# Two-layer transformer with convolution, differential attention and expert-choice routing

A Trainium2 kernel in raw Bass, and a series of changes to it. Each change is traced through the code, then its result is given.

The kernel runs two layers over 640 tokens, held as five tiles of 128 rows, and then a final normalisation. Weights stream through the six slots of `ring` on the sync queue, the tensor queue transposes and multiplies into the eight banks of `ps`, and the scalar and vector queues empty those banks. The gpsimd queue loads the rows of `x_all` and computes the inverse square roots in `rstd` and `o_rstd`. Each queue is its own instruction stream, and semaphores wrapped in `Signal` order them: `at(layer, n)` turns a per-layer count into an absolute one by adding `layer * per_layer` and multiplying by `unit`.

## The inputs

The reference program's inputs, by name, type and shape:

~~~text
x_prompt: float32 [1, 128, 1024]
x_sample: float32 [1, 512, 1024]
c: float32 [1, 1024]
cache_k: float32 [1, 2, 128, 4, 2, 64]
cache_v: float32 [1, 2, 128, 4, 128]
c_ctx: float32 [1024]
norm1_g: float32 [2, 1024]
w_mod: float32 [2, 1024, 6144]
b_mod: float32 [2, 6144]
w_in: float32 [2, 1024, 2560]
conv_w: float32 [2, 31, 512]
conv_b: float32 [2, 512]
conv_ln_g: float32 [2, 512]
conv_ln_b: float32 [2, 512]
lambda_q1: float32 [2, 64]
lambda_k1: float32 [2, 64]
lambda_q2: float32 [2, 64]
lambda_k2: float32 [2, 64]
subln_g: float32 [2, 128]
w_out: float32 [2, 1024, 1024]
norm2_g: float32 [2, 1024]
w_router: float32 [2, 1024, 16]
w_gate: float32 [2, 16, 1024, 1024]
w_up: float32 [2, 16, 1024, 1024]
w_down: float32 [2, 16, 1024, 1024]
final_norm_g: float32 [1024]
~~~

## The kernel

This version passes the check below. Parts that the changes do not touch are left out, as marked.

~~~python
import math
from contextlib import ExitStack
import numpy as np
import concourse.bass as bass
from concourse import mybir
D = 1024
DEPTH = 2
N_CTX, N_LAT, PAST = 128, 512, 128
N_TOK = N_CTX + N_LAT
H, HD = 4, 64
VD = 2 * HD
D_CONV, TAPS = 512, 31
GRID_W = 64
ROPE_BASE, ROPE_AXIS = 10000.0, HD // 2
EXPERTS, D_EXP = 16, 1024
CAP_CTX, CAP_LAT = 2 * N_CTX // EXPERTS, 2 * N_LAT // EXPERTS
CAP = CAP_LAT + CAP_CTX
EPS = 1e-6
P = 128
KD = D // P
TILES = N_TOK // P
CH = D_CONV // P
HALO = TAPS // 2
U_LEN = HALO + N_CTX + HALO + N_LAT + HALO
C_LEN = N_CTX + HALO + N_LAT
LAT0 = N_CTX + HALO
BANK = 512
UNIT = KD * BANK
SLOTS = 6
MAP_STEP = BANK + 3 * P
MOD_ORDER = (0, 1, 2, 3, 4, 5, 10, 11, 6, 7, 8, 9)
MOD_FIRST = 4
BLK = BANK // P
HALF = P // 2
STRIP = P // 4
PROJ_ORDER = (0, 1, 3, 2, 4)
BLOCKS = 4 * BLK + TILES
BLOCK_LIST = ((0, 0), (1, 0), (0, 1), (1, 1), (0, 2), (0, 3), (1, 2), (1, 3)) + tuple(
    (i, b) for i in (2, 3) for b in range(BLK))
PROJ_SLOTS = ((0, 1), (2, 3))
MOD_SLOTS = ((2, 3), (1, 0))
UNIT_SLOTS = ((2, 3, 4, 5, 1, 0), (1, 0, 4, 5, 3, 2))
OUT_SLOTS = ((1, 0), (3, 2))
MOD_LIST = ([(0, m) for m in MOD_ORDER] + [(1, m) for m in MOD_ORDER[:MOD_FIRST]],
            [(1, m) for m in MOD_ORDER[MOD_FIRST:]])
MOD_EARLY = (MOD_FIRST, 0)
MOD_BLOCK = 8
MOD_GROUP = 4
MOD_COLS = 2 * MOD_GROUP
ATT = TILES * H
OUT_TILES = (1, 2, 3, 4, 0)
C_BMOD, C_N1, C_N2, C_CB, C_LG, C_LB, C_SUB, C_ALL = 0, 48, 56, 64, 68, 72, 76, 77
class Signal:
    def __init__(self, sem, per_layer, unit=1):
        self.sem, self.per_layer, self.unit = sem, per_layer, unit
    def at(self, layer, n):
        return self.sem, (n + layer * self.per_layer) * self.unit
def build(nc, x_prompt, x_sample, c, cache_k, cache_v, c_ctx, norm1_g, w_mod, b_mod, w_in, conv_w, conv_b,
# ... lines 59 to 62 left out
    ALU, ACT = mybir.AluOpType, mybir.ActivationFunctionType
    AX = mybir.AxisListType.X
    lam_init = [0.8 - 0.6 * math.exp(-0.3 * l) for l in range(DEPTH)]
    ctx = ExitStack()
    with ctx:
        def sb(name, shape, dt=f32):
            return ctx.enter_context(nc.sbuf_tensor(name, shape, dt))
        def signal(name, per_layer=0, unit=1):
            return Signal(ctx.enter_context(nc.semaphore(name)), per_layer, unit)
        x_res = nc.dram_tensor("x_res", (N_TOK, D), f32, kind="Internal").ap()
        x_unit = nc.dram_tensor("x_unit", (N_TOK, D), f32, kind="Internal").ap()
# ... lines 74 to 145 left out
        o_ss = sb("o_ss", [P, 2, H])
        o_rstd = sb("o_rstd", [P, 2, H])
        r_max = sb("r_max", [P, 1])
        r_sum = sb("r_sum", [P, 1])
        r_exp = sb("r_exp", [P, EXPERTS])
        aff = sb("aff", [P, EXPERTS])
        pick_space = qk_flat[0:EXPERTS, 4 * D:4 * D + N_TOK + 3 * CAP]
        aff_t = pick_space[:, 0:N_TOK]
        top_v = pick_space[:, N_TOK:N_TOK + CAP]
        top_f = pick_space[:, N_TOK + CAP:N_TOK + 2 * CAP]
        top_i = pick_space[:, N_TOK + 2 * CAP:N_TOK + 3 * CAP].bitcast(u32)
        row_idx = sb("row_idx", [CAP, EXPERTS], u32)
        gsel = sb("gsel", [CAP, EXPERTS])
        ps = ctx.enter_context(nc.psum_tensor("ps", [P, 8, BANK], f32))
        consts_ready = signal("consts_ready")
        cond_loaded = signal("cond_loaded", unit=16)
        rows_loaded = signal("rows_loaded", unit=16)
        misc_loaded = signal("misc_loaded", unit=16)
        setup_transposed = signal("setup_transposed")
        setup_copied = signal("setup_copied")
        cond_ready = signal("cond_ready")
        lam_summed = signal("lam_summed")
        lam_exped = signal("lam_exped")
        lam_ready = signal("lam_ready")
        par_ready = signal("par_ready")
        past_transposed = signal("past_transposed")
        past_copied = signal("past_copied")
        proj_loaded = [signal(f"proj_loaded{b}", 3 - b, 16) for b in range(2)]
        mod_loaded = [signal(f"mod_loaded{s}", unit=16) for s in range(4)]
        out_loaded = [signal(f"out_loaded{b}", 1, 16) for b in range(2)]
        expert_loaded = [signal(f"expert_loaded{i}", EXPERTS, 16) for i in range(6)]
        expert_used = signal("expert_used", 6 * EXPERTS)
        mod_rows_done = signal("mod_rows_done", len(MOD_LIST[0]))
        mod_rows_copied = signal("mod_rows_copied", len(MOD_LIST[0]) // MOD_GROUP)
        mod_cols_done = signal("mod_cols_done", len(MOD_LIST[0]) // MOD_GROUP)
        mod1_ready = signal("mod1_ready", 1)
        mod2_ready = signal("mod2_ready", 1)
        tile_loaded = [signal(f"tile_loaded{t}", 1, 16) for t in range(TILES)]
        x_loaded = [signal(f"x_loaded{b}", 3 - b, 16) for b in range(2)]
        ssq_ready = signal("ssq_ready", TILES)
        mean_sq_ready = signal("mean_sq_ready", TILES)
        rstd_ready = signal("rstd_ready", TILES)
        x_norm_ready = signal("x_norm_ready", TILES)
        x_transposed = signal("x_transposed", TILES)
        h_lo_ready = signal("h_lo_ready", TILES)
        h_hi_ready = signal("h_hi_ready", TILES)
        halo_zero = signal("halo_zero", 1)
        proj_done = signal("proj_done", BLOCKS)
        proj_copied = signal("proj_copied", BLOCKS)
        glu_ready = signal("glu_ready", CH)
        rope_ready = signal("rope_ready", 2)
        conv_ready = signal("conv_ready", CH)
        keys_transposed = signal("keys_transposed", 1)
        keys_copied = signal("keys_copied", 1)
        cache_stored = signal("cache_stored", 2, 16)
        mean_ready = signal("mean_ready", 1)
        centred = signal("centred", CH)
        squared = signal("squared", CH)
        square_used = signal("square_used", CH)
        conv_std_ready = signal("conv_std_ready", 1)
        conv_normed = signal("conv_normed", CH)
        conv_out_ready = signal("conv_out_ready", 1)
        gate_cols_ready = signal("gate_cols_ready", 1)
        gates_transposed = signal("gates_transposed", 2)
        gates_ready = signal("gates_ready", 2)
        scores_done = signal("scores_done", ATT)
        shared_bank_done = signal("shared_bank_done", ATT - H)
        neg_m_ready = signal("neg_m_ready", ATT)
        probs_ready = signal("probs_ready", ATT)
        a_ready = signal("a_ready", ATT)
        a_transposed = signal("a_transposed", ATT)
        a_col_ready = signal("a_col_ready", ATT)
        pv_done = signal("pv_done", ATT)
        o_copied = signal("o_copied", ATT)
        o_mean_sq_ready = signal("o_mean_sq_ready", TILES)
        o_rstd_ready = signal("o_rstd_ready", TILES)
        o_normed = signal("o_normed", TILES)
        o_transposed = signal("o_transposed", TILES)
        o_mixed = signal("o_mixed", TILES)
        out_done = signal("out_done", TILES)
        out_lo_used = signal("out_lo_used", 1)
# ... lines 227 to 260 left out
        def halves(bank):
            return ps[:, bank, 0:BLK * CAP].rearrange("p (f n) -> p f n", f=BLK)
        def score_rows(s):
            at = 3 * (s % 2) * BANK
            flat = ps[:, :, :].rearrange("p b n -> p (b n)")
            if s < H:
                return flat[:, at:at + 4 * BANK].rearrange("p (m n) -> p m n", m=2)[:, :, 0:N_CTX]
            return flat[:, at:at + 2 * MAP_STEP].rearrange("p (m n) -> p m n", m=2)[:, :, 0:N_TOK]
        def tokens(t):
            return slice(t * P, (t + 1) * P)
        def vec(t):
            return 0 if t == 0 else 1
        def block_no(i, b):
            return BLOCK_LIST.index((i, b))
        def mod_slot(l, u):
            return u if u < MOD_EARLY[l] else MOD_SLOTS[l][u % 2]
        def mod_loads(l, u):
            slots = [mod_slot(j, v) for j in range(DEPTH) for v in range(len(MOD_LIST[j]))]
            n = l * len(MOD_LIST[0]) + u
            return slots[:n + 1].count(slots[n])
        def mod_at(l, n):
            u = n - MOD_BLOCK + MOD_EARLY[l]
            return u if n >= MOD_BLOCK and u < len(MOD_LIST[l]) else None
        def input_rows(t):
            return x_prompt[0] if t == 0 else x_sample[0, (t - 1) * P:t * P, :]
        @block.sync
        def _(sp):
            def rows8(w):
                return w.rearrange("(k p) n -> p k n", p=P)
            def proj_unit(l, i):
                sp.dma_start(ring[:, PROJ_SLOTS[l][i % 2], :].rearrange("p (k n) -> p k n", k=KD),
                             rows8(w_in[l])[:, :, PROJ_ORDER[i] * BANK:(PROJ_ORDER[i] + 1) * BANK])\
                  .then_inc(proj_loaded[i % 2].sem, 16)
            def mod_unit(l, u):
                layer, m = MOD_LIST[l][u]
                sp.dma_start(ring[:, mod_slot(l, u), :].rearrange("p (k n) -> p k n", k=KD),
                             rows8(w_mod[layer])[:, :, m * BANK:(m + 1) * BANK])\
                  .then_inc(mod_loaded[mod_slot(l, u)].sem, 16)
            def out_unit(l, half):
                sp.dma_start(ring[:, OUT_SLOTS[l][half], :].rearrange("p (k n) -> p k n", k=KD // 2),
                             rows8(w_out[l])[:, half * 4:half * 4 + 4, :]).then_inc(out_loaded[half].sem, 16)
            def expert_src(l, e, i):
                w, half = (w_gate, w_up)[i % 2] if i < 4 else w_down, i // 2 if i < 4 else i - 4
                return w[l, e].rearrange("(k p) n -> p k n", p=P)[:, half * 4:half * 4 + 4, :]
            def expert_unit(l, e, i):
                sp.dma_start(ring[:, UNIT_SLOTS[l][i], :].rearrange("p (k n) -> p k n", k=KD // 2), expert_src(l, e, i))\
                  .then_inc(expert_loaded[i].sem, 16)
            sp.dma_start(cond_rows[0:KD, :], c_ctx.rearrange("(k p) -> k p", p=P)).then_inc(cond_loaded.sem, 16)
            sp.dma_start(cond_rows[KD:2 * KD, :], c[0].rearrange("(k p) -> k p", p=P)).then_inc(cond_loaded.sem, 16)
            for l in range(DEPTH):
                first, units = MOD_EARLY[l], len(MOD_LIST[l])
                for u in range(first):
                    mod_unit(l, u)
                for i in range(2):
                    if l == 0:
                        sp.wait_ge(*mod_rows_done.at(l, i + 1))
                    else:
                        sp.wait_ge(*expert_used.at(l - 1, 6 * (EXPERTS - 1) + i + 1))
                    proj_unit(l, i)
                for u in range(first, first + 2):
                    if l == 0:
                        sp.wait_ge(*mod_rows_done.at(l, u - 1))
                    else:
                        sp.wait_ge(*expert_used.at(l - 1, 6 * (EXPERTS - 1) + 5 + u))
                        for t in range(TILES):
                            sp.wait_ge(*tile_loaded[t].at(l, 1))
                    mod_unit(l, u)
                for i in range(2, 4):
                    sp.wait_ge(*proj_done.at(l, block_no(i - 2, BLK - 1) + 1))
                    proj_unit(l, i)
                for n in range(MOD_BLOCK, BLOCKS):
                    u = mod_at(l, n)
                    if u is not None and u + 2 < units:
                        sp.wait_ge(*mod_rows_done.at(l, u + 1))
                        mod_unit(l, u + 2)
                    if n == 3 * BLK - 1:
                        sp.wait_ge(*proj_done.at(l, n + 1))
                        proj_unit(l, 4)
                    if n == 4 * BLK - 1:
                        sp.wait_ge(*proj_done.at(l, n + 1))
                        out_unit(l, 0)
                sp.wait_ge(*proj_done.at(l, BLOCKS))
                out_unit(l, 1)
                for i in range(6):
                    if i < 2:
                        sp.wait_ge(*mod_rows_done.at(l, units - 1 + i))
                    elif i == 2:
                        sp.wait_ge(*pv_done.at(l, ATT))
                        sp.wait_ge(*gates_transposed.at(l, 2))
                        sp.wait_ge(*conv_out_ready.at(l, 1))
                    elif i == 4:
                        sp.wait_ge(*out_lo_used.at(l, 1))
                    elif i == 5:
                        sp.wait_ge(*out_done.at(l, TILES))
                    expert_unit(l, 0, i)
                with sp.Fori(1, EXPERTS) as e:
                    for i in range(6):
                        sp.wait_ge(*expert_used.at(l, e * 6 + (i - 5)))
                        expert_unit(l, e, i)
            for t in range(TILES):
                sp.wait_ge(*y_ready.at(0, t + 1))
                dst = y_prompt[0] if t == 0 else y_sample[0, (t - 1) * P:t * P, :]
                sp.dma_start(dst, x_all[:, t, :]).then_inc(y_stored.sem, 16)
            sp.wait_ge(*y_stored.at(0, TILES))
        @block.tensor
        def _(pe):
# ... lines 367 to 377 left out
            def past_transposes():
                pe.wait_ge(*misc_loaded.at(0, 4 * DEPTH + 3 * DEPTH + 2))
                for l in range(DEPTH):
                    for h in range(H):
                        last = nc.tensor.transpose(ps[:, 1 + 4 * l, tokens(h)], past_k[:, l, tokens(h)], ident[:])
                last.then_inc(past_transposed.sem, 1)
# ... lines 384 to 393 left out
                    last = nc.tensor.matmul(ps[c * STRIP:(c + 1) * STRIP, 6, :], cond_silu[:, k, at:at + STRIP],
                                            w[:, k, :], start=(k < 4 and g == 0),
                                            stop=(k >= 4 and g == MOD_GROUP - 1))
                last.then_inc(mod_rows_done.sem, 1)
            def modulation_cols(l, group):
                pe.wait_ge(*mod_rows_copied.at(l, group + 1))
                for b in range(BLK):
                    col = MOD_COLS * (group * BLK + b)
                    last = nc.tensor.matmul(ps[:, 7, col:col + MOD_COLS], mod_rows[:, tokens(b)], pair_sum[:],
                                            start=True, stop=True)
                last.then_inc(mod_cols_done.sem, 1)
            def block_modulation(l, n):
                u = mod_at(l, n - 1)
                if u is not None and u % MOD_GROUP == MOD_GROUP - 1:
                    modulation_cols(l, u // MOD_GROUP)
                u = mod_at(l, n)
                if u is not None:
                    modulation_rows(l, u)
            def transpose_x(l, t):
                pe.wait_ge(*x_norm_ready.at(l, t + 1))
                if t >= 3:
                    pe.wait_ge(*h_lo_ready.at(l, t - 2))
                    pe.wait_ge(*h_hi_ready.at(l, t - 2))
                for k in range(KD):
                    last = nc.tensor.transpose(ps[:, 2 * (t % 3) + k // 4, tokens(k % 4)],
                                               x_all[:, t, tokens(k)], ident[:])
                last.then_inc(x_transposed.sem, 1)
            for l in range(DEPTH):
                if l == 0:
                    pe.wait_ge(*par_ready.at(0, 1))
                for u in range(MOD_EARLY[l]):
                    modulation_rows(l, u)
                    if u == 1:
                        for t in range(3):
                            transpose_x(l, t)
                if MOD_EARLY[l]:
                    modulation_cols(l, 0)
                for t in range(3 if MOD_EARLY[l] else 0, TILES):
                    transpose_x(l, t)
                pe.wait_ge(*h_lo_ready.at(l, TILES - 1))
                pe.wait_ge(*h_hi_ready.at(l, TILES - 1))
                for n, (i, b) in enumerate(BLOCK_LIST):
                    if b == 0:
                        pe.wait_ge(*proj_loaded[i % 2].at(l, i // 2 + 1))
                    w = ring[:, PROJ_SLOTS[l][i % 2], :].rearrange("p (k n) -> p k n", k=KD)
                    if n >= 3:
                        pe.wait_ge(*proj_copied.at(l, n - 2))
                    for bank, cols in ((1, slice(0, N_CTX)), (0, slice(N_CTX, N_TOK))):
                        if n == 0 and bank == 0:
                            pe.wait_ge(*h_lo_ready.at(l, TILES))
                            pe.wait_ge(*h_hi_ready.at(l, TILES))
                        for k in range(KD):
                            last = nc.tensor.matmul(
                                ps[:, 2 * (n % 3) + bank, 0:cols.stop - cols.start], w[:, k, tokens(b)],
                                mix[:, k, cols], start=(k == 0), stop=(k == KD - 1))
                    last.then_inc(proj_done.sem, 1)
                    block_modulation(l, n)
                def conv_means():
                    pe.wait_ge(*conv_ready.at(l, CH))
                    if l == 0:
                        pe.wait_ge(*past_copied.at(0, 1))
                    for c0, c1, bank in ((LAT0, C_LEN, 1), (0, N_CTX, 3)):
                        for j in range(CH):
                            last = nc.tensor.matmul(ps[:, bank, 0:c1 - c0], ones[:], acc[:, j, c0:c1],
                                                    start=(j == 0), stop=(j == CH - 1))
                    last.then_inc(mean_ready.sem, 1)
                def conv_squares():
                    for j in range(CH):
                        pe.wait_ge(*squared.at(l, j + 1))
                        if j == 0:
                            pe.wait_ge(*centred.at(l, CH))
                        for c0, c1, bank in ((LAT0, C_LEN, 5), (0, N_CTX, 3)):
                            last = nc.tensor.matmul(ps[:, bank, 0:c1 - c0], ones[:], conv_tmp[:, j % 2, c0:c1],
                                                    start=(j == 0), stop=(j == CH - 1))
                        last.then_inc(square_used.sem, 1)
                if l == 0:
                    pe.wait_ge(*proj_copied.at(l, 4 * BLK))
                    past_transposes()
                pe.wait_ge(*proj_loaded[0].at(l, 3))
                w = ring[:, PROJ_SLOTS[l][0], :].rearrange("p (k n) -> p k n", k=KD)
# ... lines 474 to 536 left out
                def o_transposes(t):
                    pe.wait_ge(*o_normed.at(l, t + 1))
                    for h in range(H):
                        last = nc.tensor.transpose(ps[:, 6, tokens(h)], o_tok[:, t % 2, h, :], ident[:])
                    last.then_inc(o_transposed.sem, 1)
# ... lines 542 to 577 left out
                def x2_transposes(i):
                    pe.wait_ge(*unit_row_ready.at(l, i + 1))
                    for k in range(KD):
                        last = nc.tensor.transpose(ps[:, 4 + k // 4, tokens(k % 4)], x_norm[:, tokens(k)], ident[:])
                    last.then_inc(x2_transposed.sem, 1)
# ... lines 583 to 591 left out
                def aff_transpose(i):
                    pe.wait_ge(*aff_ready.at(l, i + 1))
                    if i > 0:
                        pe.wait_ge(*aff_copied.at(l, i))
                    nc.tensor.transpose(ps[0:EXPERTS, 7, 0:P], aff[:], ident[:]).then_inc(aff_transposed.sem, 1)
# ... lines 597 to 637 left out
                def picked_transposes(e):
                    pe.wait_ge(*gathered.at(l, e + 1))
                    for k in range(KD):
                        last = nc.tensor.transpose(ps[:, 6 + k // 4, (k % 4) * CAP:(k % 4 + 1) * CAP],
                                                   picked[:, tokens(k)], ident[0:CAP, 0:CAP])
                    last.then_inc(picked_transposed.sem, 1)
# ... lines 644 to 676 left out
                def result_transposes(e):
                    pe.wait_ge(*picked_scaled.at(l, e + 2))
                    for k in range(KD):
                        if k % BLK == 0:
                            pe.wait_ge(*result_copied.at(l, 2 * e + k // BLK + 1))
                        last = nc.tensor.transpose(ps[0:CAP, 6 + k // BLK, tokens(k % BLK)], result_t[:, k, :], ident[:])
                    last.then_inc(result_back.sem, 1)
                picked_transposes(0)
                with nc.Fori(0, EXPERTS, engines=[mybir.EngineType.PE], hint_back_edge=True) as e:
                    gate_up(e)
                    pe.wait_ge(*result_taken.at(l, e + 1))
                    picked_transposes(e + 1)
                    down(e)
                    result_transposes(e)
        @block.scalar
        def _(act):
            for src, at in ((b_mod, C_BMOD), (norm1_g, C_N1), (norm2_g, C_N2), (conv_b, C_CB),
                            (conv_ln_g, C_LG), (conv_ln_b, C_LB), (subln_g, C_SUB)):
                n = src.shape[1] // P
                act.dma_start(par_rows[at:at + n, :, :], src.rearrange("l (k p) -> k l p", p=P))\
                   .then_inc(rows_loaded.sem, 16)
            act.dma_start(conv_rows, conv_w.rearrange("l t (k p) -> (t k) l p", p=P)).then_inc(rows_loaded.sem, 16)
            act.wait_ge(*consts_ready.at(0, 2))
            act.wait_ge(*setup_transposed.at(0, 1))
            nc.scalar.activation(cond_silu[:, :, MOD_COLS - 2:MOD_COLS].rearrange("p k v -> p v k"),
                                 ps[:, 0, 0:2 * KD].rearrange("p (v k) -> p v k", v=2), ACT.Silu)\
              .then_inc(cond_ready.sem, 1)
            def copy_mod_rows(l, group):
                act.wait_ge(*mod_rows_done.at(l, (group + 1) * MOD_GROUP))
                if l + group > 0:
                    act.wait_ge(*mod_cols_done.at(l, group))
                nc.scalar.activation(mod_rows, ps[:, 6, :], ACT.Copy).then_inc(mod_rows_copied.sem, 1)
            def block_mod_rows(l, n):
                u = mod_at(l, n)
                if u is not None and u % MOD_GROUP == MOD_GROUP - 1:
                    copy_mod_rows(l, u // MOD_GROUP)
            for l in range(DEPTH):
                def square_tile(t):
                    act.wait_ge(*tile_loaded[t].at(l, 1))
                    if t > 0:
                        act.wait_ge(*ssq_ready.at(l, t))
                    nc.scalar.activation(x_tile[:, 1, :], x_all[:, t, :], ACT.Square, accum_out=ssq[:, t:t + 1])\
                      .then_inc(ssq_ready.sem, 1)
                def h_hi(t):
                    act.wait_ge(*x_transposed.at(l, t + 1))
                    if t == 0:
                        act.wait_ge(*mod1_ready.at(l, 1))
                    for k in range(4, KD):
                        last = nc.scalar.activation(mix[:, k, tokens(t)], ps[:, 2 * (t % 3) + 1, tokens(k - 4)],
                                                    ACT.Identity, scale=scale1[:, l, k, vec(t):vec(t) + 1],
                                                    bias=mod[:, l, k, vec(t):vec(t) + 1])
                    last.then_inc(h_hi_ready.sem, 1)
                if MOD_EARLY[l]:
                    for t in range(TILES):
                        square_tile(t)
                    copy_mod_rows(l, 0)
                    for t in range(TILES):
                        h_hi(t)
                else:
                    for t in range(3):
                        square_tile(t)
                    for t in range(TILES):
                        h_hi(t)
                        if t + 3 < TILES:
                            square_tile(t + 3)
                if l == 0:
                    act.wait_ge(*lam_summed.at(0, 1))
                    nc.scalar.activation(lam_e[:], lam_e[:], ACT.Exp).then_inc(lam_exped.sem, 1)
                for n, (i, b) in enumerate(BLOCK_LIST):
                    lat, con = ps[:, 2 * (n % 3), :], ps[:, 2 * (n % 3) + 1, 0:N_CTX]
                    act.wait_ge(*proj_done.at(l, n + 1))
                    if i == 0:
                        if b == 0:
                            act.wait_ge(*halo_zero.at(l, 1))
                        nc.scalar.activation(u[:, b, HALO + LAT0:HALO + LAT0 + N_LAT], lat, ACT.Copy)
                        last = nc.scalar.activation(u[:, b, HALO:HALO + N_CTX], con, ACT.Copy)
                    elif i == 1:
                        if b >= 2:
                            act.wait_ge(*glu_ready.at(l, b - 1))
                        nc.scalar.activation(conv_tmp[:, b % 2, LAT0:C_LEN], lat, ACT.Sigmoid)
# ... lines 757 to 813 left out
                def mix_o(t):
                    act.wait_ge(*o_transposed.at(l, t + 1))
                    nc.scalar.activation(mix[:, CH:KD, tokens(t)], ps[:, 6, :].rearrange("p (h n) -> p h n", h=H),
                                         ACT.Copy, scale=sub_cols[:, l:l + 1]).then_inc(o_mixed.sem, 1)
# ... lines 818 to 854 left out
                    act.dma_start(x_unit[tokens(OUT_TILES[i]), :], x_norm[:]).then_inc(unit_stored.sem, 16)
                def h2_hi(i):
                    v = vec(OUT_TILES[i])
                    act.wait_ge(*x2_transposed.at(l, i + 1))
                    if i > 0:
                        act.wait_ge(*logits_done.at(l, i))
                    for k in range(4, KD):
                        last = nc.scalar.activation(h2_t[:, k, :], ps[:, 5, tokens(k - 4)], ACT.Identity,
                                                    scale=scale2[:, k, v:v + 1], bias=mod[:, l, 3 * KD + k, v:v + 1])
                    last.then_inc(h2_hi_ready.sem, 1)
                def router_exp(i):
                    act.wait_ge(*r_max_ready.at(l, i + 1))
                    nc.scalar.activation(r_exp[:], ps[:, 6, 0:EXPERTS], ACT.Exp, bias=r_max[:],
                                         accum_out=r_sum[:]).then_inc(r_exp_ready.sem, 1)
                unit_rows(0)
                h2_hi(0)
                for i in range(1, TILES - 1):
                    unit_rows(i)
                    router_exp(i - 1)
                    h2_hi(i)
                router_exp(TILES - 2)
                unit_rows(TILES - 1)
                h2_hi(TILES - 1)
                router_exp(TILES - 1)
                with act.Fori(0, EXPERTS) as e:
                    for half in range(2):
                        act.wait_ge(*expert_used.at(l, e * 6 + 3))
                        nc.scalar.activation(silu_g[:, half, :].rearrange("p (f n) -> p f n", f=BLK),
                                             halves(half), ACT.Silu)\
                          .then_inc(silu_ready.sem, 1)
                    for half in range(2):
                        if half == 0:
                            act.wait_ge(*result_lo_done.at(l, e + 1))
                        else:
                            act.wait_ge(*expert_used.at(l, e * 6 + 6))
                        nc.scalar.activation(result_t[:, half * BLK:(half + 1) * BLK, :], halves(4 + half), ACT.Copy)\
                          .then_inc(result_copied.sem, 1)
            for t in range(TILES):
                act.wait_ge(*tile_loaded[t].at(DEPTH, 1))
                if t > 0:
                    act.wait_ge(*ssq_ready.at(DEPTH, t))
                nc.scalar.activation(x_tile[:, 1, :], x_all[:, t, :], ACT.Square, accum_out=ssq[:, t:t + 1])\
                  .then_inc(ssq_ready.sem, 1)
            act.wait_ge(*cache_stored.at(DEPTH - 1, 2))
        @block.vector
        def _(dve):
            steps = [0]
            def step(ins):
                ins.then_inc(dve_step.sem, 1)
                steps[0] += 1
                return steps[0]
            def own(n):
                dve.wait_ge(dve_step.sem, n)
            def setup_columns():
                dve.wait_ge(*consts_ready.at(0, 2))
                nc.vector.tensor_reduce(pair_sum[:], ident[:].rearrange("p (c n) -> p n c", c=4)[:, 0:MOD_COLS, :], AX, ALU.add)
                dve.wait_ge(*setup_transposed.at(0, 2))
                nc.vector.tensor_copy(conv_cols[:].rearrange("p l n -> p (l n)"), ps[:, 7, 0:DEPTH * TAPS * CH])
                nc.vector.tensor_copy(par_cols[:].rearrange("p l n -> p (l n)"),
                                      ps[:, 7, DEPTH * TAPS * CH:DEPTH * (TAPS * CH + C_ALL)])\
                  .then_inc(par_ready.sem, 1)
                dve.wait_ge(*par_ready.at(0, 1))
            def setup_lambda():
                dve.wait_ge(*misc_loaded.at(0, 4 * DEPTH + 3 * DEPTH + 2))
                own(step(nc.vector.tensor_tensor(lam_prod, lam_rows[:, :, 0:4:2, :], lam_rows[:, :, 1:4:2, :], ALU.mult)))
                nc.vector.tensor_reduce(lam_e[:], lam_prod, AX, ALU.add).then_inc(lam_summed.sem, 1)
            def setup_past():
                dve.wait_ge(*past_transposed.at(0, 1))
                for layer in range(DEPTH):
                    last = nc.vector.tensor_copy(past_k_t[:, layer].rearrange("p h n -> p (h n)"),
                                                 ps[:, 1 + 4 * layer, :])
                last.then_inc(past_copied.sem, 1)
            def setup_constants():
                dve.wait_ge(*lam_exped.at(0, 1))
                for l in range(DEPTH):
                    nc.vector.tensor_scalar(neg_lam[:, l:l + 1], lam_e[:, l, 1:2], lam_e[:, l, 0:1], -lam_init[l],
                                            ALU.subtract, ALU.add)
                    last = nc.vector.tensor_scalar(sub_cols[:, l:l + 1], par_cols[:, l, C_SUB:C_SUB + 1],
                                                   1.0 - lam_init[l], None, ALU.mult)
                last.then_inc(setup_copied.sem, 1)
            setup_columns()
            for l in range(DEPTH):
# ... lines 937 to 945 left out
                def gain(dst, layer, q, at):
                    g = par_cols[:, layer, at:at + KD].unsqueeze(2).to_broadcast([P, KD, 2])
                    return nc.vector.scalar_tensor_tensor(dst, mod[:, layer, q * KD:(q + 1) * KD, :], 1.0, g,
                                                          ALU.add, ALU.mult)
                def tile_mean_square(t):
                    dve.wait_ge(*ssq_ready.at(l, t + 1))
                    nc.vector.tensor_scalar(mean_sq[:, t:t + 1], ssq[:, t:t + 1], 1.0 / D, EPS,
                                            ALU.mult, ALU.add).then_inc(mean_sq_ready.sem, 1)
                def normalise(t):
                    dve.wait_ge(*rstd_ready.at(l, t + 1))
                    nc.vector.tensor_scalar(x_all[:, t, :], x_all[:, t, :], rstd[:, t:t + 1], None, ALU.mult)\
                      .then_inc(x_norm_ready.sem, 1)
                def h_lo(t):
                    dve.wait_ge(*x_transposed.at(l, t + 1))
                    v = vec(t)
                    for k in range(4):
                        last = nc.vector.tensor_scalar(mix[:, k, tokens(t)], ps[:, 2 * (t % 3), tokens(k)],
                                                       scale1[:, l, k, v:v + 1], mod[:, l, k, v:v + 1],
                                                       ALU.mult, ALU.add)
                    last.then_inc(h_lo_ready.sem, 1)
                if l > 0:
                    dve.wait_ge(*mod1_ready.at(l, 1))
# ... lines 968 to 984 left out
                def glu(b):
                    dve.wait_ge(*proj_copied.at(l, block_no(1, b) + 1))
                    for ucol, col, n in ((HALO, 0, N_CTX), (HALO + LAT0, LAT0, N_LAT)):
                        dst = u[:, b, ucol:ucol + n]
                        last = nc.vector.tensor_tensor(dst, dst, conv_tmp[:, b % 2, col:col + n], ALU.mult)
                    last.then_inc(glu_ready.sem, 1)
# ... lines 991 to 1062 left out
                def spread_gates():
                    g2 = mod[:, l, 5 * KD:6 * KD, :]
                    nc.vector.tensor_copy(gate2_cols[:, :, 0:CAP_LAT], g2[:, :, 1:2].to_broadcast([P, KD, CAP_LAT]))
                    nc.vector.tensor_copy(gate2_cols[:, :, CAP_LAT:CAP],
                                          g2[:, :, 0:1].to_broadcast([P, KD, CAP_CTX]))\
                      .then_inc(gate_cols_ready.sem, 1)
                def row_max(s):
                    dve.wait_ge(*scores_done.at(l, s + 1))
                    nc.vector.tensor_reduce(neg_m[:, s % 2, :], score_rows(s), AX, ALU.max, negate=True)\
                      .then_inc(neg_m_ready.sem, 1)
                def o_norm(t):
                    b = t % 2
                    own(step(nc.vector.tensor_tensor(o_sq[:], o_tok[:, b], o_tok[:, b], ALU.mult)))
                    own(step(nc.vector.tensor_reduce(o_ss[:, b, :], o_sq[:], AX, ALU.add)))
                    nc.vector.tensor_scalar(o_ss[:, b, :], o_ss[:, b, :], 1.0 / VD, EPS, ALU.mult, ALU.add)\
                      .then_inc(o_mean_sq_ready.sem, 1)
                def o_scale(t):
                    b = t % 2
                    dve.wait_ge(*o_rstd_ready.at(l, t + 1))
                    nc.vector.tensor_tensor(o_tok[:, b], o_tok[:, b],
                                            o_rstd[:, b, :].unsqueeze(2).to_broadcast([P, H, VD]), ALU.mult)\
                      .then_inc(o_normed.sem, 1)
# ... lines 1085 to 1125 left out
                def mean_square(i):
                    dve.wait_ge(*ssq2_ready.at(l, i + 1))
                    nc.vector.tensor_scalar(mean_sq[:, TILES:TILES + 1], ssq[:, TILES:TILES + 1], 1.0 / D, EPS,
                                            ALU.mult, ALU.add).then_inc(mean_sq2_ready.sem, 1)
# ... lines 1130 to 1138 left out
                def router_max(i):
                    dve.wait_ge(*logits_done.at(l, i + 1))
                    nc.vector.tensor_reduce(r_max[:], ps[:, 6, 0:EXPERTS], AX, ALU.max, negate=True)\
                      .then_inc(r_max_ready.sem, 1)
                def affinity(i):
                    dve.wait_ge(*r_exp_ready.at(l, i + 1))
                    own(step(nc.vector.reciprocal(r_sum[:], r_sum[:])))
                    nc.vector.tensor_scalar(aff[:], r_exp[:], r_sum[:], None, ALU.mult).then_inc(aff_ready.sem, 1)
                def take_aff(i):
                    dve.wait_ge(*aff_transposed.at(l, i + 1))
                    nc.vector.tensor_copy(aff_t[:, tokens(OUT_TILES[i])], ps[0:EXPERTS, 7, 0:P])\
                      .then_inc(aff_copied.sem, 1)
                    dve.wait_ge(*aff_copied.at(l, i + 1))
# ... lines 1152 to 1161 left out
                def top_latent(r0, r1):
                    top_rounds(slice(N_CTX, N_TOK), 0, range(r0, r1), CAP_LAT // 8)
# ... lines 1164 to 1214 left out
                def gated_result(e):
                    dve.wait_ge(*result_back.at(l, e + 1))
                    dve.wait_ge(*residual_written[0].at(l, e + 3))
                    nc.vector.scalar_tensor_tensor(added, ps[0:CAP, 6:8, :].rearrange("p b n -> p (b n)"),
                                                   gsel[:, bass.ds(e, 1)], gate2[:], ALU.mult, ALU.mult)\
                      .then_inc(result_taken.sem, 1)
# ... lines 1221 to 1226 left out
            def last_mean_square(t):
                dve.wait_ge(*ssq_ready.at(DEPTH, t + 1))
                nc.vector.tensor_scalar(mean_sq[:, t:t + 1], ssq[:, t:t + 1], 1.0 / D, EPS, ALU.mult, ALU.add)\
                  .then_inc(mean_sq_ready.sem, 1)
            dve.wait_ge(*gain_loaded.at(0, 1))
            last_mean_square(0)
            for t in range(TILES):
                if t + 1 < TILES:
                    last_mean_square(t + 1)
                dve.wait_ge(*rstd_ready.at(DEPTH, t + 1))
                nc.vector.scalar_tensor_tensor(x_all[:, t, :], x_all[:, t, :], rstd[:, t:t + 1], gain_rows,
                                               ALU.mult, ALU.mult).then_inc(y_ready.sem, 1)
        @block.gpsimd
        def _(pool):
            steps = [0]
            def step(ins):
                ins.then_inc(pool_step.sem, 1)
                steps[0] += 1
                return steps[0]
            def own(n):
                pool.wait_ge(pool_step.sem, n)
            def inv_sqrt(dst, src, ready):
                nc.gpsimd.tensor_tensor(dst, src, neg_half[:, 0:src.shape[1]], ALU.pow).then_inc(ready.sem, 1)
# ... lines 1250 to 1256 left out
            def load_x(dst, l, t, loaded):
                src = input_rows(t) if l == 0 else x_res[tokens(t), :]
                pool.dma_start(dst, src).then_inc(loaded.sem, 16)
# ... lines 1260 to 1272 left out
            for l in range(DEPTH):
                for t in range(TILES):
                    load_x(x_all[:, t, :], l, t, tile_loaded[t])
                for t in range(TILES):
                    pool.wait_ge(*mean_sq_ready.at(l, t + 1))
                    inv_sqrt(rstd[:, t:t + 1], mean_sq[:, t:t + 1], rstd_ready)
                for at in (0, HALO + N_CTX, U_LEN - HALO):
                    last = nc.gpsimd.memset(u[:, :, at:at + HALO], 0.0)
# ... lines 1281 to 1287 left out
                def o_inv_sqrt(t):
                    pool.wait_ge(*o_mean_sq_ready.at(l, t + 1))
                    inv_sqrt(o_rstd[:, t % 2, :], o_ss[:, t % 2, :], o_rstd_ready)
# ... lines 1291 to 1330 left out
            for t in range(TILES):
                load_x(x_all[:, t, :], DEPTH, t, tile_loaded[t])
            for t in range(TILES):
                pool.wait_ge(*mean_sq_ready.at(DEPTH, t + 1))
                inv_sqrt(rstd[:, t:t + 1], mean_sq[:, t:t + 1], rstd_ready)
_INS = ['x_prompt', 'x_sample', 'c', 'cache_k', 'cache_v', 'c_ctx', 'norm1_g', 'w_mod', 'b_mod', 'w_in', 'conv_w',
        'conv_b', 'conv_ln_g', 'conv_ln_b', 'lambda_q1', 'lambda_k1', 'lambda_q2', 'lambda_k2', 'subln_g', 'w_out',
        'norm2_g', 'w_router', 'w_gate', 'w_up', 'w_down', 'final_norm_g']
_OUTS = [((1, N_CTX, D), 'float32'), ((1, N_LAT, D), 'float32'), ((1, DEPTH, N_CTX, H, 2, HD), 'float32'),
# ... lines 1340 to 1348 left out
def kernel(**inputs):
# ... lines 1350 to 1357 left out
    for name, a in given.items():
        arrays[f"in_{name}_dram"] = a
        args.append(nc.dram_tensor(f"in_{name}_dram", a.shape, _mybir.dt.from_np(a.dtype), kind="ExternalInput").ap())
    for i, (shape, dtype) in enumerate(_OUTS):
        dt = _mybir.dt.from_np(_np.dtype(dtype))
        args.append(nc.dram_tensor(f"out_{i}_dram", shape, dt, kind="ExternalOutput").ap())
# ... lines 1364 to 1367 left out
~~~

## The check

Each version is built for the chip and then run in the instruction-level simulator with its race detector on. The run must end, and the outputs must be finite and agree with the reference within bounds. A version can fail by a data race (a PSUM bank conflict among them), a semaphore race, a deadlock, NaN or inf, wrong values, a read of memory that it has not written, or a refusal by the build. The simulator fills memory that was never written with NaN and refuses most reads of bytes that still belong to an earlier tile.

## Change 1, to the kernel above

~~~diff
--- before.py
+++ after.py
@@ -430,8 +430,8 @@
                     modulation_cols(l, 0)
                 for t in range(3 if MOD_EARLY[l] else 0, TILES):
                     transpose_x(l, t)
-                pe.wait_ge(*h_lo_ready.at(l, TILES - 1))
-                pe.wait_ge(*h_hi_ready.at(l, TILES - 1))
+                pe.wait_ge(*h_lo_ready.at(l, 1))
+                pe.wait_ge(*h_hi_ready.at(l, 1))
                 for n, (i, b) in enumerate(BLOCK_LIST):
                     if b == 0:
                         pe.wait_ge(*proj_loaded[i % 2].at(l, i // 2 + 1))
~~~

The change lowers the counts that the tensor queue awaits on `h_lo_ready` and `h_hi_ready` before the projection blocks from `TILES - 1` to 1. Two things are to be checked: whether `mix[:, k, 0:N_CTX]` is fully written before block 0's context matmuls read it, and whether `h_hi(3)` has finished reading bank 1 of `ps` before those matmuls write that bank.

`mix[:, k, 0:N_CTX]` holds tile 0's columns alone. `h_lo(0)` writes k 0 to 3, `h_hi(0)` writes k 4 to 7, and each puts its increment on the last of its four instructions. Count 1 on both semaphores therefore covers the context operand, and the first place holds.

`transpose_x` puts tile t in banks `2 * (t % 3) + k // 4`, so tile 3 lies in banks 0 and 1, and `h_hi(3)` reads bank 1 before giving the layer's fourth `h_hi_ready`. Block 0 starts with bank 1 and writes `ps[:, 1, 0:128]`, where tile 3's k = 4 lies. The wait for `TILES` stands only before bank 0. `transpose_x(l, 4)` has already awaited 2, so the new wait for 1 adds nothing. At count 2 the scalar queue still has `h_hi(2)` and `h_hi(3)` to finish while the tensor queue writes bank 1.

The Trainium skill's page "PSUM — Partial Sum Buffer" says that two engines on one bank and quadrant collide without arbitration. The matmul and the read are unordered.

Verdict: it fails with a data race.

Result: the version failed with a data race.

~~~text
PsumBankConflict: PSUM bank conflict (core 0): Activation READ(ps) and the earlier PE WRITE(ps) both use PSUM bank 1, partitions 0-31, and nothing orders them: the earlier instruction is PE instruction #87 and engine Activation is only synchronized with PE instructions through #73. Two engines may not access one 2048-byte PSUM bank within the same 32-partition quadrant at the same time, reads included and whether or not their bytes overlap (here partitions 0-127 on PE and 0-127 on Activation): the bank is one single-ported RAM per partition and the hardware does not arbitrate. On trn2 the NEFF runs to completion and NRT reports TRAINIUM_NC_ERROR_TYPE_PSUM_COLLISION (NRT_EXEC_COMPLETED_WITH_ERR, code 1004), a colliding read can return corrupted data and a colliding Activation or DVE write is mostly dropped; measured for every pairing of a PE write, an Activation read or write and a DVE read or write in one block, clean across quadrants and across banks. Order the two with a semaphore wait, or put them on different banks. (neuron-cc's scheduler fences such pairs, in a pass concourse does not run; Tile serializes the accesses to each PSUM bank.)
[cut]
~~~

## Change 2, to the kernel above

~~~diff
--- before.py
+++ after.py
@@ -322,8 +322,6 @@
                         sp.wait_ge(*mod_rows_done.at(l, u - 1))
                     else:
                         sp.wait_ge(*expert_used.at(l - 1, 6 * (EXPERTS - 1) + 5 + u))
-                        for t in range(TILES):
-                            sp.wait_ge(*tile_loaded[t].at(l, 1))
                     mod_unit(l, u)
                 for i in range(2, 4):
                     sp.wait_ge(*proj_done.at(l, block_no(i - 2, BLK - 1) + 1))
~~~

The change removes the sync queue's waits on every `tile_loaded[t]` before layer 1's first two `mod_unit` loads. Two things are to be checked: whether the `expert_used` waits alone put those loads after the last reads of `ring` slots 1 and 0, and whether every access to `x_all` that needs a loaded tile is ordered without the sync queue having waited on `tile_loaded`.

`MOD_EARLY[1]` is 0, so u is 0 and 1, and `mod_slot(1, u)` gives slots 1 and 0. In layer 0 `UNIT_SLOTS[0]` puts expert units 4 and 5 there. The sync loop reloads unit i of expert e on `expert_used.at(l, e * 6 + (i - 5))`, the count for unit i of expert e - 1. By that numbering units 4 and 5 of expert 15 are counts 95 and 96. The remaining wait, `6 * (EXPERTS - 1) + 5 + u`, asks for exactly 95 and 96, so both loads follow the last reads of their slots.

`mod_unit` writes `ring`, not `x_all`. `square_tile(t)` itself awaits `tile_loaded[t].at(l, 1)`, which is 32 in layer 1, and then raises `ssq_ready`. `tile_mean_square(t)` awaits that, the gpsimd loop awaits `mean_sq_ready`, `normalise(t)` awaits `rstd_ready`, and `transpose_x` awaits `x_norm_ready`. All these strides are 5, so layer 0's counts cannot satisfy layer 1. The sync queue reads `x_all` only for the output, behind `y_ready`. Each of these accesses is behind its tile's load.

Verdict: it passes the check.

Result: the version passed the check.

## Change 3, to the kernel above

~~~diff
--- before.py
+++ after.py
@@ -182,9 +182,9 @@
         mod2_ready = signal("mod2_ready", 1)
         tile_loaded = [signal(f"tile_loaded{t}", 1, 16) for t in range(TILES)]
         x_loaded = [signal(f"x_loaded{b}", 3 - b, 16) for b in range(2)]
-        ssq_ready = signal("ssq_ready", TILES)
-        mean_sq_ready = signal("mean_sq_ready", TILES)
-        rstd_ready = signal("rstd_ready", TILES)
+        ssq_ready = signal("ssq_ready", 1)
+        mean_sq_ready = signal("mean_sq_ready", 1)
+        rstd_ready = signal("rstd_ready", 1)
         x_norm_ready = signal("x_norm_ready", TILES)
         x_transposed = signal("x_transposed", TILES)
         h_lo_ready = signal("h_lo_ready", TILES)
~~~

The change sets the per-layer stride of `ssq_ready`, `mean_sq_ready` and `rstd_ready` to 1 in place of `TILES`. Two things are to be checked: whether `ssq_ready.at(l, t + 1)` for l > 0 is reached only after that layer's Square has written `ssq[:, t:t + 1]`, and whether `rstd_ready.at(DEPTH, t + 1)` is reached only after the final pass has written `rstd[:, t:t + 1]`.

`square_tile` raises `ssq_ready` five times in layer 0. `at` adds `layer * per_layer`, so with stride 1 `ssq_ready.at(1, t + 1)` asks for t + 2, which is 2 to 6. For t from 0 to 3 layer 0's five increments already suffice, and the first place does not hold.

The gpsimd loop raises `rstd_ready` five times per layer, 10 before the final pass, while `rstd_ready.at(DEPTH, t + 1)` asks for 3 to 7. The second place does not hold either, but layer 1 comes sooner.

There `normalise(t)` asks `rstd_ready` for 2 to 5 over t from 0 to 3, and the vector queue saw 5 in layer 0. The chain from `tile_loaded[t]` through Square, mean and `inv_sqrt` no longer holds it back. It rescales `x_all[:, t, :]` in place with layer 0's `rstd`, unordered against the gpsimd queue's DMAs on those bytes, `load_x` among them. The Squares' own `ssq_ready` waits are hollow too, but those instructions still await `tile_loaded[t]` at 32, so `normalise` races first.

Verdict: it fails with a data race.

Result: the version failed with a data race.

~~~text
RaceCondition: Single-core race (core 0)
WRITE(qk) without proper synchronization with prior op READ(qk) that updates residual_written0 to 304, but this WRITE only waited on residual_written0 >= 288. The prior op is SDMA packets on SWDGE queue 0 (qPoolDynamic) engines 0,1,2,3,4,5,6,7,8,9,10,11,12,13,14,15 (#63 on engine 0).
Prior Instruction I-6204 :  PL DMACopy out=[dt.float32@x_res_set:[[1024, 640], [1, 1024]]] in=[dt.float32@qk_set+2048:[[5120, 80], [1, 1024]], dt.uint32@row_idx_set+15:[[16, 80], [1, 1]], R[Pool_last_index_6202]] queue=qPoolDynamic mode=Copy oob_is_err=True cce_op=AluOpType.add single_packet=False ant_dge_precooked=False  update:S[residual_written0]+=16
[cut]
~~~

## Change 4, to the kernel above

~~~diff
--- before.py
+++ after.py
@@ -713,8 +713,6 @@
             for l in range(DEPTH):
                 def square_tile(t):
                     act.wait_ge(*tile_loaded[t].at(l, 1))
-                    if t > 0:
-                        act.wait_ge(*ssq_ready.at(l, t))
                     nc.scalar.activation(x_tile[:, 1, :], x_all[:, t, :], ACT.Square, accum_out=ssq[:, t:t + 1])\
                       .then_inc(ssq_ready.sem, 1)
                 def h_hi(t):
~~~

The change removes from `square_tile` the scalar queue's wait on `ssq_ready` for the previous tile's Square. Two things are to be checked: whether successive Squares' writes to `x_tile[:, 1, :]` are ordered without a wait between them, and whether `ssq_ready.at(l, t + 1)` still tells `tile_mean_square` that `ssq[:, t:t + 1]` has been written.

In layer 0 `MOD_EARLY[0]` is 4, so the scalar queue issues five Squares in a row through `square_tile`. Each writes the same 1024 columns, `x_tile[:, 1, :]`. What remains between two of them is `act.wait_ge(*tile_loaded[t].at(l, 1))`, which counts a DMA of the gpsimd queue; the five `load_x` calls are issued in a row and depend on no Square. The Trainium skill's page "ScalarE: Activation LUTs" measures back-to-back ACTIVATEs as overlapping by about 93 ns, so the next Square can start while its predecessor is still writing. Nothing orders the two writes.

Each Square keeps its `.then_inc(ssq_ready.sem, 1)`, which fires as that instruction completes. The queue is strict FIFO, so increment t + 1 of a layer belongs to tile t, and `tile_mean_square` still finds its column written. The second place holds.

The statistic leaves through `accum_out`, and every tile replaces the shared bytes, so the fault is not a wrong sum. It is a pair of unordered writes to `x_tile`, which the check's race detector forbids.

Verdict: it fails with a data race.

Result: the version failed with a data race.

~~~text
RaceCondition: Single-core race (core 0)
WRITE(x_tile) without proper synchronization with prior op WRITE(x_tile) which is Activation instruction #10, but this WRITE is only synchronized with Activation instructions through #0.
Prior Instruction I-3500 : ACT Activation wait:S[tile_loaded0]>=16 out=[dt.float32@x_tile_set+1024:[[2048, 128], [1, 1024]], dt.float32@ssq_set:[[6, 128], [1, 1]]] in=[dt.float32@qk_set:[[5120, 128], [1, 1024]], 0, 1, 0] func=ActivationFunctionType.Square  update:S[ssq_ready]++1
Current Instruction I-3502 : ACT Activation wait:S[tile_loaded1]>=16 out=[dt.float32@x_tile_set+1024:[[2048, 128], [1, 1024]], dt.float32@ssq_set+1:[[6, 128], [1, 1]]] in=[dt.float32@qk_set+1024:[[5120, 128], [1, 1024]], 0, 1, 0] func=ActivationFunctionType.Square  update:S[ssq_ready]++1
~~~
